# A change to a kernel

A Trainium2 kernel in Tile for eight cores. Each change is traced through the code before it is run; then its result is given, and at the end why.

## The inputs

From the reference program:

~~~python
D_MODEL = 1024
BATCH = 1
SEQ = 512
DEPTH = 2
CHUNK = 64
N_MIXERS = 2
N_SB_LAYERS = (DEPTH + 1) // 2
N_TM_LAYERS = DEPTH // 2
SB_HEADS = 16
SB_HEAD_DIM = D_MODEL // SB_HEADS
SB_QBLOCK = 128
TM_CHUNK = 128
TM_GROUPS = 8
TM_GROUP_DIM = D_MODEL // TM_GROUPS
D_FF = -(-8 * D_MODEL // (3 * 256)) * 256
EPS = 1e-6
kernel_name = "hybrid_stickbreak_tokenmlp_swiglu"
_drawn_inputs = setup_float32
def setup_float32(seed: int = 0) -> dict:
    key = jax.random.key(0)
    ks = jax.random.split(key, 24)
    D = D_MODEL
    def nrm(k, shape, s):
        return jax.random.normal(k, shape, jnp.float32) * s
    return {
        "x": nrm(ks[0], (BATCH, SEQ, D), 1.0),
        "c": nrm(ks[1], (BATCH, D), 1.0),
        "mix_ada_w": nrm(ks[2], (DEPTH, D, 3 * D), 0.5 * D ** -0.5),
        "mix_ada_b": nrm(ks[3], (DEPTH, 3 * D), 0.02),
        "mix_pre_g": 1.0 + nrm(ks[4], (DEPTH, D), 0.02),
        "mix_post_g": 1.0 + nrm(ks[5], (DEPTH, D), 0.02),
        "sb_w_qkv": nrm(ks[6], (N_SB_LAYERS, D, 3 * D), D ** -0.5),
        "sb_w_o": nrm(ks[7], (N_SB_LAYERS, D, D), D ** -0.5),
        "tm_w_in": nrm(ks[8], (N_TM_LAYERS, D, 2 * D), D ** -0.5),
        "tm_ln_g": 1.0 + nrm(ks[9], (N_TM_LAYERS, D), 0.02),
        "tm_w_s": nrm(ks[10], (N_TM_LAYERS, TM_GROUPS, TM_CHUNK, TM_CHUNK), TM_CHUNK ** -0.5),
        "tm_b_s": 1.0 + nrm(ks[11], (N_TM_LAYERS, TM_GROUPS, TM_CHUNK), 0.02),
        "tm_w_out": nrm(ks[12], (N_TM_LAYERS, D, D), D ** -0.5),
        "ffn_ada_w": nrm(ks[13], (DEPTH, D, 3 * D), 0.5 * D ** -0.5),
        "ffn_ada_b": nrm(ks[14], (DEPTH, 3 * D), 0.02),
        "ffn_pre_g": 1.0 + nrm(ks[15], (DEPTH, D), 0.02),
        "ffn_post_g": 1.0 + nrm(ks[16], (DEPTH, D), 0.02),
        "ffn_w_gate": nrm(ks[17], (DEPTH, D, D_FF), D ** -0.5),
        "ffn_w_up": nrm(ks[18], (DEPTH, D, D_FF), D ** -0.5),
        "ffn_w_down": nrm(ks[19], (DEPTH, D_FF, D), D_FF ** -0.5),
    }
def setup_float32(seed=0):
    import zlib
    import numpy as np
    out = dict(_drawn_inputs(seed))
    spreads = {}
    factors = {'mix_pre_g': 5.84,
     'mix_post_g': 6.536,
     'tm_ln_g': 59.49,
     'tm_b_s': 52.241,
     'ffn_pre_g': 5.039,
     'ffn_post_g': 22.288}
    for name, (base, spread) in spreads.items():
        noise = np.random.default_rng([zlib.crc32(name.encode()), seed]).standard_normal(out[name].shape)
        drawn = base * np.exp(spread * noise) if base else spread * noise
        out[name] = __import__('jax').numpy.asarray(drawn.astype(out[name].dtype))
    for name, factor in factors.items():
        out[name] = (out[name] * factor).astype(out[name].dtype)
    return out
def setup_inputs():
    return {k: jnp.asarray(v).astype(jnp.bfloat16) for k, v in setup_float32(0).items()}
~~~

## The kernel

This version passes the check below.

~~~python
import concourse.bass as bass
from concourse import mybir
AF = mybir.ActivationFunctionType
ALU = mybir.AluOpType
AX = mybir.AxisListType
BF = mybir.dt.bfloat16
F32 = mybir.dt.float32
F32R = mybir.dt.float32r
F16 = mybir.dt.float16
ET = mybir.EngineType
C8 = ("core_a", "core_b", "hbm")
GROUPS = [list(range(8))]
EPS = 1e-6
D = 1024
FF = 352
FILL = 0.6
BULK = 3.0
WINDOW = 0.1
LATE = 1.0
PRIO = {"ada": 0.0, "x": 0.0, "fold_v": 0.0, "v0": 0.0, "v1": 0.0, "zeros": 0.0, "vectors": 0.1, "later": 0.4, "later2": 0.4, "mix": 0.4, "att0": 0.0, "att1": 0.1, "loads": 0.5,
        "PG1": 1.0, "GN2": 0.0, "PG2": 1.0, "GN3": 1.0, "PG3": 2.0}
BULKS = [[3.0] * 4 for _ in range(4)]
STAGE = [[0.0, 0.0, 0.0, 0.0], [0.5, 0.5, 0.5, 0.5], [1.0, 1.0, 1.0, 1.0], [1.5, 1.5, 1.5, 1.5]]
HD = BF
FT = [(0, 128), (128, 128), (256, 96)]
HOP = {"PE": 0.25, "ACT": 0.22, "DVE": 0.18, "POOL": 0.1, "SP": 0.0}
def input_shard_spec():
    return {
        "mix_ada_w": (None, None, C8),
        "ffn_ada_w": (None, None, C8),
        "mix_ada_b": (None, C8),
        "ffn_ada_b": (None, C8),
        "sb_w_o": (None, C8, None),
        "tm_w_out": (None, C8, None),
        "ffn_w_gate": (None, None, C8),
        "ffn_w_up": (None, None, C8),
        "ffn_w_down": (None, C8, None),
        "tm_w_s": (None, C8, None, None),
        "tm_b_s": (None, C8, None),
        "tm_ln_g": (None, C8),
    }
class Weaver:
    def __init__(self):
        self.free = {"PE": 3.1, "ACT": 0.0, "DVE": 0.0, "POOL": 0.0, "SP": 0.0, "DMA": 0.0}
        self.ev = {}
        self.prio = dict(PRIO)
        self.bulk = {}
        self.sent = 0.0
        self.live = []
        self.table = None
        self.slots = []
    def level(self, c, stage):
        self.prio[f"c{c}"] = STAGE[c][stage]
        self.bulk[f"c{c}"] = BULKS[c][stage]
    def put(self, slots, t):
        for s in slots:
            s.t = t
            self.slots.append(s)
    def _find(self, n):
        self.slots.sort(key=lambda s: s.t)
        return self.slots[:n] if len(self.slots) >= n else None
    def _take(self, got):
        self.slots = self.slots[len(got):]
        return got
    def spawn(self, gen, name):
        self._step([gen, None, name], None)
    def _step(self, th, value):
        try:
            th[1] = th[0].send(value)
        except StopIteration:
            if th in self.live:
                self.live.remove(th)
            return
        if th not in self.live:
            self.live.append(th)
    def dma(self, t, dur):
        start = max(self.free["DMA"], t)
        self.free["DMA"] = start + dur
        return start + dur
    def _start(self, req):
        t = 0.0
        for w in req[2]:
            if isinstance(w, str):
                if w not in self.ev:
                    return None
                w = self.ev[w]
            t = max(t, w)
        if len(req) > 4:
            f = self._find(req[4])
            if f is None:
                return None
            t = max([t] + [s.t for s in f])
        return t
    def _switch(self, req, name):
        late = LATE if req[0] == "ACT" and len(req) > 3 and req[3] and req[3] != self.table else 0.0
        return late + (self.bulk.get(name, BULK) if len(req) > 3 and req[3] == "bulk" else 0.0)
    def run(self):
        while self.live:
            can = []
            for th in self.live:
                r = self._start(th[1])
                if r is None:
                    continue
                req = th[1]
                if isinstance(req[1], tuple):
                    own = HOP["DVE"] if req[0][0] == "+" else 0.0
                    at = {"DVE": r - own, "ACT": r}
                    e, d = min(zip(req[0].strip("+").split("/"), req[1]),
                               key=lambda a: max(at[a[0]], self.free[a[0]]) + a[1] + HOP[a[0]])
                    r = at[e]
                    req = (e, d) + tuple(req[2:])
                can.append((max(r, self.free[req[0]]), r + self.prio[th[2]] + self._switch(req, th[2]), th, req))
            assert can, "streams wait for each other"
            first = min(c[0] for c in can)
            s, _, th, req = min((c for c in can if c[0] <= first + WINDOW), key=lambda c: c[1])
            two = isinstance(th[1][1], tuple)
            if req[0] == "ACT" and len(req) > 3 and req[3] and req[3] != self.table:
                s = max(s, self.free["ACT"] + 1.3)
            if req[0] == "PE":
                self.idle(s - self.free["PE"])
            self.free[req[0]] = s + req[1]
            if req[0] == "ACT" and len(req) > 3 and req[3]:
                self.table = req[3]
            t = s + req[1] + HOP[req[0]]
            if len(req) > 4:
                t = (t, self._take(self._find(req[4])))
            self._step(th, (t, req[0]) if two else t)
class Slot:
    def __init__(self, tile_):
        self.t = 0.0
        self.f = tile_[:]
        self.b = tile_[:].bitcast(BF)
        self.h = tile_[:].bitcast(F16)
    def x(self, dt):
        return self.h if dt == F16 else self.b
def kernel(tc, ins, outs):
    nc = tc.nc
    out = outs[0]
    W = Weaver()
    with (
        tc.sbuf_pool(name="const", bufs=1) as cp,
        tc.psum_pool(name="ps", bufs=1) as pp,
        nc.allow_low_precision(reason="the sums of squares are rounded once, to the array's fp32r"),
    ):
        W.slots = [Slot(pp.tile([128, 512], F32, name=f"bank{i}")) for i in range(7)]
        warm = pp.tile([128, 512], F32, name="warm")
        made = {}
        def T(name, shape, dt):
            if name not in made:
                made[name] = cp.tile(shape, dt, name=name)
            return made[name]
        pid = nc.sync.partition_id()
        rowa = cp.tile([32, 128], BF, name="rowa")
        nc.vector.memset(rowa[:], 0.0)
        rows = cp.tile([96, 128], BF, name="rows")
        nc.vector.memset(rows[:], 0.0)
        def move(eng, dst, src):
            if eng == "ACT":
                nc.scalar.copy(dst, src)
            else:
                nc.vector.tensor_copy(dst, src)
        def vec_rows(eng, tile_, r0, ap, n):
            eng.dma_start(out=tile_[r0:r0 + n, :], in_=ap.rearrange("l (k f) -> (l k) f", f=128))
        vec_rows(nc.scalar, rowa, 0, ins["c"], 8)
        vec_rows(nc.scalar, rowa, 8, ins["mix_ada_b"], 6)
        vec_rows(nc.scalar, rowa, 16, ins["mix_pre_g"], 16)
        x64 = cp.tile([64, D], BF, name="x64")
        xv = ins["x"][0].rearrange("(tt s i) d -> tt s i d", tt=4, s=8)
        for tt in range(4):
            nc.sync.dma_start(out=x64[16 * tt:16 * tt + 16, :], in_=xv[tt, bass.ds(pid, 1)][0])
        ADA = [("mix_ada_w", 0), ("ffn_ada_w", 0), ("mix_ada_w", 1), ("ffn_ada_w", 1)]
        PRE = [16, 32, 24, 40]
        POST = [16, 48, 24, 56]
        SYNC = mybir.DependencyInfo(mybir.DependencyClass.Sync, mybir.DependencyReason.DATA)
        loads, lend = [], []
        def load(dst, src, us, after=None, t=0.0):
            d = nc.sync.dma_start(out=dst, in_=src)
            if after is not None:
                tc.add_manual_dep(d.ins, after.ins.name, SYNC, reason="load order")
            t = max(t, W.free["SP"])
            if len(loads) >= 7:
                w = 3 if len(loads) < 18 else 1
                tc.add_manual_dep(d.ins, loads[-w].ins.name, SYNC, reason="load window")
                t = max(t, lend[-w])
            W.free["SP"] = t + 0.45
            loads.append(d)
            lend.append(W.dma(t + 0.45, us) + 2.0)
            return lend[-1]
        def load_k(dst, src, us, **kw):
            v = src.rearrange("(k p) f -> p k f", p=128)
            load(dst[:, 0:4], v[:, 0:4], us, **kw)
            return load(dst[:, 4:8], v[:, 4:8], us)
        W.free["SP"] = 3.6
        wa = [cp.tile([128, 8, 384], BF, name=f"wa{a}") for a in range(4)]
        t_wa0 = load_k(wa[0][:], ins["mix_ada_w"][0], 1.2)
        wqkv = cp.tile([128, 8, 3, 128], BF, name="wqkv")
        qv = ins["sb_w_qkv"][0].rearrange("(k p) (n s f) -> n s p k f", p=128, n=3, s=8)
        for n in (1, 0):
            t_wqkv = load(wqkv[:, :, n, :], qv[n, bass.ds(pid, 1)][0], 1.46)
        identf = cp.tile([128, 128], F32, name="identf")
        nc.gpsimd.memset(identf[:], 0.0)
        nc.gpsimd.affine_select(out=identf[:], in_=identf[:], compare_op=ALU.not_equal, fill=1.0,
                                base=0, pattern=[[-1, 128]], channel_multiplier=1)
        ident16 = cp.tile([128, 128], F16, name="ident16")
        nc.vector.tensor_copy(ident16[:], identf[:])
        identr = cp.tile([128, 128], F32R, name="identr")
        nc.vector.tensor_copy(identr[:], identf[:])
        ident = cp.tile([128, 128], BF, name="ident")
        nc.vector.tensor_copy(ident[:], identf[:])
        mhalf = cp.tile([128, 1], F32, name="mhalf")
        nc.gpsimd.memset(mhalf[:], -0.5)
        tri = cp.tile([128, 128], F32, name="tri")
        nc.gpsimd.memset(tri[:], -1.0)
        negones = cp.tile([128, 128], F32R, name="negones")
        nc.vector.tensor_copy(negones[:], tri[:])
        nc.gpsimd.affine_select(out=tri[:], in_=tri[:], compare_op=ALU.is_ge, fill=0.0,
                                base=0, pattern=[[-1, 128]], channel_multiplier=1)
        uneg = cp.tile([128, 128], F32R, name="uneg")
        nc.vector.tensor_copy(uneg[:], tri[:])
        negm = cp.tile([128, 128], BF, name="negm")
        nc.gpsimd.memset(negm[:], -1e30)
        nc.gpsimd.affine_select(out=negm[:], in_=negm[:], compare_op=ALU.is_ge, fill=0.0,
                                base=0, pattern=[[-1, 128]], channel_multiplier=1)
        vec_rows(nc.gpsimd, rows, 16, ins["mix_post_g"], 16)
        vec_rows(nc.gpsimd, rows, 32, ins["ffn_pre_g"], 16)
        vec_rows(nc.gpsimd, rows, 48, ins["ffn_post_g"], 16)
        vec_rows(nc.gpsimd, rows, 64, ins["ffn_ada_b"], 6)
        vec_rows(nc.gpsimd, rows, 70, ins["tm_ln_g"], 1)
        brow = cp.tile([1, 128], BF, name="brow")
        nc.gpsimd.dma_start(out=brow[:], in_=ins["tm_b_s"][0])
        s16 = cp.tile([128, 16], F32, name="s16")
        nc.vector.tensor_reduce(s16[:], identf[:].rearrange("p (r i) -> p i r", r=8), axis=AX.X, op=ALU.add)
        bsum = cp.tile([128, 8, 16], F32R, name="bsum")
        nc.vector.tensor_copy(bsum[:], s16[:].unsqueeze(1).to_broadcast([128, 8, 16]))
        ssel = cp.tile([128, 2, 32], BF, name="ssel")
        nc.vector.memset(ssel[:], 0.0)
        zsel = cp.tile([64, 4, 2, 32], BF, name="zsel")
        nc.vector.memset(zsel[:], 0.0)
        for j in range(2):
            nc.vector.tensor_copy(ssel[:, j, 16 * j:16 * j + 16], s16[:])
            nc.vector.tensor_copy(zsel[:, :, j, 16 * j:16 * j + 16],
                                  identf[0:64, 0:64].rearrange("p (t i) -> p t i", t=4))
        ones1 = cp.tile([1, 128], BF, name="ones1")
        nc.vector.memset(ones1[:], 1.0)
        m0r = cp.tile([128, 8, 3], F32, name="m0r")
        m1r = cp.tile([128, 8, 3], F32, name="m1r")
        m2r = cp.tile([128, 8, 6], F32, name="m2r")
        h0r = [cp.tile([128, 8, 8, 32], F16, name=f"h0r{h}") for h in range(2)]
        hr = [cp.tile([128, 8, 8, 16], BF, name=f"hr{c}") for c in range(4)]
        dr = [cp.tile([128, D], BF, name=f"dr{c}") for c in range(4)]
        sr = [cp.tile([128, 8, 6], F32, name=f"sr{c}") for c in range(4)]
        fr = [cp.tile([128, 8, 128], BF, name=f"fr{c}") for c in range(4)]
        shared = [m0r[:], m1r[:], m2r[:]] + [t[:] for t in h0r + hr + dr + sr + fr]
        wo = cp.tile([128, D], BF, name="wo")
        wgu = [cp.tile([128, 8, 2, FF], BF, name=f"wgu{l}") for l in range(2)]
        wd = [cp.tile([128, 3, D], BF, name=f"wd{l}") for l in range(2)]
        win = cp.tile([128, 8, 2, 128], BF, name="win")
        wsr = cp.tile([128, 128], BF, name="wsr")
        wout = cp.tile([128, D], BF, name="wout")
        with tc.collective(replica_groups=GROUPS, shared_outs=shared, sems=41) as cc:
            sems = iter(cc.sems)
            def send(dst, src, pat, us, kind="repeat", **kw):
                s = next(sems)
                inc = cc.remote_dma_broadcast_einops(dst, src, remote_sem=s, **{kind: pat}, **kw)
                cc.wait_inc(s, inc, acquire=[dst])
                W.sent = max(W.sent, W.free["POOL"] + 0.85) + us
                return W.sent + 0.35
            gA = cp.tile([128, 32], F32, name="gA")
            gT = cp.tile([128, 96], F32, name="gT")
            sc = cp.tile([128, 8, 2], BF, name="sc")
            ms = cp.tile([128, 12], F32, name="ms")
            xr = [cp.tile([128, 128], F32, name=f"xr{c}") for c in range(4)]
            GT = cp.tile([128, 8], F32, name="GT")
            shl = cp.tile([128, 8, 2], BF, name="shl")
            row = {(k, a): cp.tile([128, 128], F32, name=f"{k}{a}") for k in ("PG", "GN") for a in range(4)}
            shift = [None] * 4
            wq16 = cp.tile([128, 8, 3, 128], F16, name="wq16")
            bq = cp.tile([128, 2], F32, name="bq")
            bv = cp.tile([128, 1], F32, name="bv")
            wsT = cp.tile([128, 128], BF, name="wsT")
            bb = cp.tile([128, 128], F32, name="bb")
            qT = cp.tile([128, 512], F32R, name="qT")
            kT = [cp.tile([128, 512], F32R, name=f"kT{i}") for i in range(2)]
            jkt = cp.tile([128, 1], F32, name="jkt")
            vS = cp.tile([128, 4, 128], BF, name="vS")
            def ada_mv(a, t):
                t, sl = yield ("PE", 0.6, [t, "silu_c"], "bulk", 1)
                ps = sl[0].f[:, 0:6].rearrange("p (j e) -> p j e", e=2)
                for j in range(3):
                    for k in range(8):
                        nc.tensor.matmul(ps[:, j, :], wa[a][:, k, j * 128:(j + 1) * 128], sc[:, k, :],
                                         start=(k == 0), stop=(k == 7))
                t = yield ("DVE", 0.27, [t] if a % 2 == 0 else [t, "gT"])
                m3 = T(f"m3{a}", [128, 3], F32)
                b0 = 64 + 3 * (a // 2)
                bsrc = gA[:, 8 + 3 * (a // 2):11 + 3 * (a // 2)] if a % 2 == 0 else gT[:, b0:b0 + 3]
                nc.vector.tensor_tensor(m3[:], ps[:, :, 0], bsrc, ALU.add)
                nc.vector.tensor_tensor(ms[:, 3 * a:3 * a + 3], ps[:, :, 1], m3[:], ALU.add)
                W.put(sl, t)
                return t
            def ada_g(m24, t):
                t = yield ("DVE", 0.2, [t])
                nc.vector.scalar_tensor_tensor(GT[:], m24[:, 8:16], 1.0, gA[:, 16:24], ALU.add, ALU.mult)
                nc.vector.tensor_copy(shl[:, :, 0], m24[:, 0:8])
                t = yield ("DVE", 0.1, [])
                nc.vector.tensor_tensor(shl[:, :, 1], m24[:, 0:8], shl[:, :, 0], ALU.subtract)
                return t
            def ada_rows(a, kind, src, t):
                t = yield ("DVE", 0.34, [t, "gT"])
                pg = T(f"{kind}col{a}", [128, 8], F32)
                if kind == "PG":
                    nc.vector.tensor_tensor(pg[:], src, gT[:, POST[a]:POST[a] + 8], ALU.mult)
                else:
                    nc.vector.scalar_tensor_tensor(pg[:], src, 1.0, (gT if a % 2 else gA)[:, PRE[a]:PRE[a] + 8],
                                                   ALU.add, ALU.mult)
                bc = T(f"bc{kind}{a % 2}", [128, 8, 16], F32R)
                nc.vector.tensor_copy(bc[:], pg[:].unsqueeze(2).to_broadcast([128, 8, 16]))
                t, sl = yield ("PE", 0.1, [t], None, 1)
                ps = sl[0].f
                nc.tensor.matmul(ps[:, 0:128], bc[:].rearrange("p o i -> p (o i)"), identr[:], start=True, stop=True)
                t, e = yield ("DVE/ACT", (0.2, 0.17), [t])
                move(e, row[kind, a][:], ps[:, 0:128])
                W.put(sl, t)
                W.ev[f"{kind}{a}"] = t
            def bias_mv(cols, t):
                sl = None
                for c, (f, m) in enumerate(cols):
                    if sl is None:
                        t, sl = yield ("PE", 0.21, [t], None, 1)
                        ps = sl[0].f[:, 0:2 * len(cols)].rearrange("p (j e) -> p j e", e=2)
                    else:
                        t = yield ("PE", 0.21, [])
                    for k in range(8):
                        nc.tensor.matmul(ps[0:m, c, :], f(k), shl[:, k, :], start=(k == 0), stop=(k == 7))
                return sl, ps, t
            def bias_out(dst, sl, ps, t, groups):
                t = yield ("DVE", 0.1 * len(groups), [t])
                for c0, c1, m in groups:
                    nc.vector.tensor_reduce(dst[0:m, c0:c1], ps[0:m, c0:c1, :], axis=AX.X, op=ALU.add)
                W.put(sl, t)
                return t
            def start():
                jk = [T(f"jk{i}", [64, 512], BF) for i in range(2)]
                ss = T("ss0", [64, 2], F32)
                tA = yield ("ACT", 0.6, [5.6], "exp")
                nc.scalar.activation(jk[0][:], x64[:, 0:512], AF.Square, accum_out=ss[:, 0:1])
                yield ("DVE", 0.65, [5.6])
                nc.vector.scalar_tensor_tensor(jk[1][:], x64[:, 512:1024], 1.0, x64[:, 512:1024], ALU.mult, ALU.mult,
                                               accum_out=ss[:, 1:2])
                t = yield ("DVE", 0.14, [tA])
                v = T("v0", [64, 1], F32)
                nc.vector.tensor_scalar(v[:], ss[:, 0:1], ss[:, 1:2], 1.0 / D, ALU.add, ALU.mult)
                nc.vector.tensor_scalar(v[:], v[:], EPS, None, ALU.add)
                t = yield ("POOL", 0.5, [t])
                r = T("r0", [64, 1], F32)
                nc.gpsimd.tensor_tensor(r[:], v[:], mhalf[0:64], ALU.pow)
                t = yield ("DVE", 0.35, [t])
                xn = T("xn0", [64, D], F16)
                nc.vector.tensor_scalar(xn[:], x64[:], r[:], None, ALU.mult)
                t, sl = yield ("PE", 0.4, [t], None, 1)
                tp = sl[0].h[:, 0:512].rearrange("p (k t) -> p k t", k=8)
                for k in range(8):
                    nc.tensor.transpose(tp[:, k, :], xn[:, k * 128:(k + 1) * 128], ident16[0:64, 0:64])
                hs = T("hs0", [128, 2, 8, 32], F16)
                tA = yield ("DVE", 0.33, [t])
                nc.vector.tensor_copy(hs[:, 0], tp[:, :, 0:32])
                tB = yield ("ACT", 0.3, [t])
                nc.scalar.copy(hs[:, 1], tp[:, :, 32:64])
                W.put(sl, max(tA, tB))
                yield ("POOL", 0.15, [tA])
                W.ev["h0A"] = send(h0r[0][:].rearrange("p r k t -> p r (k t)"),
                                   hs[:, 0].rearrange("p k t -> p (k t)"), "R p f -> S p R f", 1.46)
                yield ("POOL", 0.15, [tB, "m0_sent"])
                W.ev["h0B"] = send(h0r[1][:].rearrange("p r k t -> p r (k t)"),
                                   hs[:, 1].rearrange("p k t -> p (k t)"), "R p f -> S p R f", 1.46)
                W.spawn(load_stream(), "loads")
            def start_ada():
                t, sl = yield ("PE", 0.1, [4.8], None, 1)
                rt = sl[0].b
                nc.tensor.transpose(rt[:, 0:32], rowa[:], ident[0:32, 0:32])
                t = yield ("DVE", 0.3, [t])
                nc.vector.tensor_copy(gA[:], rt[:, 0:32])
                W.put(sl, t)
                ex = cp.tile([128, 8], F32, name="ex")
                nc.vector.tensor_scalar(ex[:], gA[:, 0:8], -1.0, 80.0, ALU.mult, ALU.min)
                t = yield ("ACT", 0.1, [t], "exp")
                nc.scalar.activation(ex[:], ex[:], AF.Exp)
                t = yield ("DVE", 0.9, [t])
                nc.vector.tensor_scalar(ex[:], ex[:], 1.0, None, ALU.add)
                nc.vector.reciprocal(ex[:], ex[:])
                sf = cp.tile([128, 8], F32, name="sf")
                nc.vector.tensor_tensor(sf[:], ex[:], gA[:, 0:8], ALU.mult)
                nc.vector.tensor_copy(sc[:, :, 0], sf[:])
                nc.vector.tensor_tensor(sc[:, :, 1], sf[:], sc[:, :, 0], ALU.subtract)
                W.ev["silu_c"] = t
                t = yield from ada_mv(0, t_wa0)
                yield ("POOL", 0.15, [t])
                t = send(m0r[:], ms[:, 0:3], "R p f -> S p R f", 0.05)
                W.ev["m0_sent"] = t
                m24 = m0r[:].rearrange("p r j -> p (r j)")
                t = yield from ada_g(m24, t)
                W.spawn(fold_qkv(max(t, t_wqkv)), "ada")
                W.spawn(fold_v(t), "fold_v")
                W.spawn(bias_v(t), "fold_v")
                sl, ps, t = yield from bias_mv([((lambda k, n=n: wqkv[:, k, n, :]), 128) for n in range(2)], t)
                t = yield from bias_out(bq, sl, ps, t, [(0, 2, 128)])
                t = yield ("DVE", 0.1, [t])
                nc.vector.tensor_scalar(bq[:, 0:1], bq[:, 0:1], 0.125, None, ALU.mult)
                W.ev["bq"] = t
                yield from ada_rows(0, "PG", m24[:, 16:24], t)
            def fold_qkv(t):
                for k in range(8):
                    yield ("DVE", 0.18, [t])
                    nc.vector.tensor_scalar(wq16[:, k, 0:2].rearrange("p n f -> p (n f)"),
                                            wqkv[:, k, 0:2].rearrange("p n f -> p (n f)"), GT[:, k:k + 1], None,
                                            ALU.mult)
                W.ev["wq16"] = W.free["DVE"] - 0.7
            def fold_v(t):
                for k in range(8):
                    t1, e = yield ("DVE/ACT", (0.12, 0.22), [t, "wv"])
                    if e == "ACT":
                        nc.scalar.activation(wq16[:, k, 2], wqkv[:, k, 2], AF.Copy, scale=GT[:, k:k + 1])
                    else:
                        nc.vector.tensor_scalar(wq16[:, k, 2], wqkv[:, k, 2], GT[:, k:k + 1], None, ALU.mult)
                W.ev["wv16"] = t1
            def bias_v(t):
                yield ("PE", 0.0, [t, "wv"])
                sl, ps, t = yield from bias_mv([((lambda k: wqkv[:, k, 2, :]), 128)], t)
                W.ev["bv"] = yield from bias_out(bv, sl, ps, t, [(0, 1, 128)])
            def zeros():
                yield ("DVE", 0.7, [2.0])
                for i in range(2):
                    z = slice(64 - 64 * i, 128 - 64 * i)
                    nc.vector.tensor_scalar(kT[i][z, :], mhalf[z, 0:1].to_broadcast([64, 512]), 0.0, None, ALU.mult)
            def vectors():
                t, sl = yield ("PE", 0.1, [15.0], None, 1)
                rt = sl[0].b
                nc.tensor.transpose(rt[:, 0:96], rows[:], ident[0:96, 0:96])
                t = yield ("DVE", 0.2, [t])
                nc.vector.tensor_copy(gT[:], rt[:, 0:96])
                W.put(sl, t)
                W.ev["gT"] = t
                t, sl = yield ("PE", 0.64, [20.0], "bulk", 1)
                for c in range(4):
                    o = sl[0].f[:, 128 * c:128 * c + 128]
                    for j in range(2):
                        for q in range(4):
                            nc.tensor.matmul(o[32 * q:32 * q + 32, :], zsel[:, c, j, :],
                                             x64[:, (2 * q + j) * 128:(2 * q + j + 1) * 128],
                                             start=(j == 0), stop=(j == 1), skip_group_check=True)
                t = yield ("DVE", 0.8, [t])
                for c in range(4):
                    nc.vector.tensor_copy(xr[c][:], sl[0].f[:, 128 * c:128 * c + 128])
                W.put(sl, t)
            lt = {}
            def load_stream():
                yield ("SP", 0.0, [])
                trig = cc.last_trigger
                W.ev["wv"] = load(wqkv[:, :, 2, :], qv[2, bass.ds(pid, 1)][0], 1.46, after=trig, t=W.free["POOL"] + 1.0)
                W.ev["wa1"] = load_k(wa[1][:], ins[ADA[1][0]][ADA[1][1]], 1.2)
                load(wo[:], ins["sb_w_o"][0], 0.8)
                def ffn(l):
                    for n, nm in ((0, "ffn_w_gate"), (1, "ffn_w_up")):
                        v = ins[nm][l].rearrange("(k p) f -> p k f", p=128)
                        load(wgu[l][:, 0:4, n, :], v[:, 0:4], 1.1)
                        t = load(wgu[l][:, 4:8, n, :], v[:, 4:8], 1.1)
                    W.ev[f"wgu{l}"] = t
                    for f, (f0, fm) in enumerate(FT):
                        t = load(wd[l][0:fm, f, :], ins["ffn_w_down"][l, f0:f0 + fm, :], 0.8)
                    W.ev[f"wd{l}"] = t
                ffn(0)
                wv_ = ins["tm_w_in"][0].rearrange("(k p) (n s f) -> n s p k f", p=128, n=2, s=8)
                for n in range(2):
                    t = load(win[:, :, n, :], wv_[n, bass.ds(pid, 1)][0], 1.46)
                W.ev["win"] = t
                W.ev["wsr"] = load(wsr[:], ins["tm_w_s"][0, 0], 0.2)
                for a in (2, 3):
                    W.ev[f"wa{a}"] = load_k(wa[a][:], ins[ADA[a][0]][ADA[a][1]], 1.2)
                load(wout[:], ins["tm_w_out"][0], 0.8)
                ffn(1)
            def later():
                t = yield from ada_mv(1, "wa1")
                W.prio["later"] = PRIO["later2"]
                yield ("POOL", 0.15, [t])
                t = send(m1r[:], ms[:, 3:6], "R p f -> S p R f", 0.05)
                m24 = m1r[:].rearrange("p r j -> p (r j)")
                shift[1] = m24[:, 0:8]
                W.ev["sh1"] = t
                yield from ada_rows(1, "GN", m24[:, 8:16], t)
                W.spawn(ada_rows(1, "PG", m24[:, 16:24], t), "PG1")
                yield from ada_mv(2, "wa2")
                t = yield from ada_mv(3, "wa3")
                yield ("POOL", 0.15, [t])
                t = send(m2r[:], ms[:, 6:12], "R p f -> S p R f", 0.07)
                t = yield ("DVE", 0.15, [t])
                m2 = cp.tile([128, 2, 8, 3], F32, name="m2")
                nc.vector.tensor_copy(m2[:], m2r[:].rearrange("p r (a j) -> p a r j", a=2))
                for a in (2, 3):
                    mm = m2[:, a - 2].rearrange("p r j -> p (r j)")
                    shift[a] = mm[:, 0:8]
                    W.ev[f"sh{a}"] = t
                    W.spawn(ada_rows(a, "GN", mm[:, 8:16], t), f"GN{a}")
                    W.spawn(ada_rows(a, "PG", mm[:, 16:24], t), f"PG{a}")
                W.prio["later"] = PRIO["mix"]
                t, sl = yield ("PE", 0.1, ["wsr"], None, 1)
                ps = sl[0].b
                nc.tensor.transpose(ps[:, 0:128], wsr[:], ident[:])
                t = yield ("DVE", 0.3, [t])
                nc.vector.tensor_copy(wsT[:], ps[:, 0:128])
                nc.vector.memset(wsT[64:128, 0:64], 0.0)
                W.put(sl, t)
                t, sl = yield ("PE", 0.1, [], None, 1)
                ps = sl[0].f
                nc.tensor.matmul(ps[:, 0:128], ones1[:], brow[:], start=True, stop=True)
                t = yield ("DVE", 0.2, [t])
                nc.vector.tensor_copy(bb[:], ps[:, 0:128])
                W.ev["mix"] = t
                W.put(sl, t)
            BANKS = [[[(0, 0, 256, 0), (1, 128, 128, 256)]],
                     [[(0, 256, 256, 0), (1, 256, 256, 256)], [(2, 256, 256, 0), (3, 384, 128, 256)]]]
            def attention(h):
                hs = slice(h * 256, h * 256 + 256)
                t0 = f"h0{'AB'[h]}"
                mov = [h0r[h][:, :, k, :].rearrange("p r (t i) -> p t r i", t=2) for k in range(8)]
                tq, sq = [], {}
                for n in (1, 0):
                    for kk in (0, 4):
                        if n not in sq:
                            t, sq[n] = yield ("PE", 0.52, [t0, "wq16"], "bulk" if h else None, 1)
                        else:
                            t = yield ("PE", 0.52, [], "bulk" if h else None)
                        for k in range(kk, kk + 4):
                            nc.tensor.matmul(sq[n][0].f[:, 0:256], wq16[:, k, n, :], mov[k],
                                             start=(k == 0), stop=(k == 7))
                    tq.append(t)
                W.spawn(values(h, t0, mov), f"v{h}")
                tk = yield ("DVE", 0.78, [tq[0], "bq"])
                for i in range(2):
                    pr = slice(64 * i, 64 * i + 64)
                    nc.vector.tensor_scalar(kT[i][pr, hs], sq[1][0].f[pr, 0:256], bq[pr, 1:2], None, ALU.add)
                W.put(sq[1], tk)
                tq = yield ("ACT", 0.36, [tq[1], "bq"])
                nc.scalar.activation(qT[:, hs], sq[0][0].f[:, 0:256], AF.Identity, scale=0.125, bias=bq[:, 0:1])
                W.put(sq[0], tq)
                W.ev[f"qkv{h}"] = max(tq, tk)
                res = {}
                for i in range(2):
                    res[i] = []
                    for bank in BANKS[h]:
                        t, sz = yield ("PE", 0.4, [max(tq, tk), f"qkv{h - 1}" if h else 0.0], None, 1)
                        z = sz[0].f
                        first = True
                        for (s, c0, w, off) in bank:
                            nc.tensor.matmul(z[:, off:off + w], kT[i][:, s * 128:(s + 1) * 128], qT[:, c0:c0 + w],
                                             start=first, stop=False, skip_group_check=True)
                            first = False
                            if s * 128 >= c0:
                                d = off + s * 128 - c0
                                nc.tensor.matmul(z[:, d:d + 128], ident[:], negm[:], start=False, stop=False,
                                                 skip_group_check=True)
                        wt = bank[-1][2] + bank[-1][3]
                        key = f"{h}{i}{bank[0][0]}"
                        L = T(f"L{key}", [128, 512], F32R)
                        W.spawn(softplus(h, key, z, L, wt, t), f"att{h}")
                        res[i].append((z, L, wt, bank, f"L{key}", sz, key))
                exps = []
                for i in range(2):
                    blocks = [(r[0], r[1]) + b + (r[4], m) for m, r in enumerate(res[i]) for b in r[3]]
                    for j, (z, L, s, c0, w, off, t, m) in enumerate(blocks):
                        later_ = blocks[j + 1:]
                        n = w + sum(b[4] for b in later_)
                        t = yield ("PE", n / 1900, [t] + [b[6] for b in later_])
                        nc.tensor.matmul(z[:, off:off + w], uneg[:], L[:, off:off + w], start=False,
                                         stop=not later_, skip_group_check=True)
                        for e, (z2, L2, s2, t2, w2, off2, _, _) in enumerate(later_):
                            nc.tensor.matmul(z[:, off + t2 - c0:off + t2 - c0 + w2], negones[:], L2[:, off2:off2 + w2],
                                             start=False, stop=(e == len(later_) - 1), skip_group_check=True)
                        if j + 1 == len(blocks) or blocks[j + 1][7] != m:
                            z, L, wt, bank, _, sz, key = res[i][m]
                            a = T(f"a{key}", [128, 512], BF)
                            exps.append((i, m, a, wt, bank, f"a{key}"))
                            W.spawn(exp(key, z, a, wt, sz, t, h == 0 and i == 1), f"att{h}")
                so = None
                for i, m, a, wt, bank, ready in exps:
                    if so is None:
                        t, so = yield ("PE", 0.03 + wt / 1350, [ready, f"vS{h}"], None, 1)
                        o = so[0].f
                    else:
                        t = yield ("PE", 0.03 + wt / 1350, [ready, f"vS{h}"])
                    for e, (s, c0, w, off) in enumerate(bank):
                        c0 -= 256 * h
                        nc.tensor.matmul(o[64 * i:64 * i + 64, c0:c0 + w], vS[:, s, 64 * i:64 * i + 64],
                                         a[:, off:off + w], start=(m == 0 and e == 0),
                                         stop=(m == len(res[i]) - 1 and e == len(bank) - 1), skip_group_check=True)
                os_ = T(f"os{h}", [128, 256], BF)
                for c in range(2):
                    t2, e = yield ("DVE/ACT", (0.2, 0.17), [t])
                    move(e, os_[:, c * 128:c * 128 + 128], o[:, c * 128:c * 128 + 128])
                    W.ev[f"os{2 * h + c}"] = t2
                    W.level(2 * h + c, 0)
                    W.spawn(chain(2 * h + c, os_[:, c * 128:c * 128 + 128], f"os{2 * h + c}"), f"c{2 * h + c}")
                W.put(so, t2)
            def values(h, t0, mov):
                sv = None
                for kk in range(0, 8, 2):
                    if kk:
                        t = yield ("PE", 0.25, [], "bulk")
                    else:
                        t, sv = yield ("PE", 0.25, [t0, "wv16"], "bulk", 1)
                    for k in range(kk, kk + 2):
                        nc.tensor.matmul(sv[0].f[:, 0:256], wq16[:, k, 2, :], mov[k], start=(k == 0), stop=(k == 7))
                vT = T(f"vT{h}", [128, 256], BF)
                t = yield ("DVE", 0.39, [t, "bv"])
                nc.vector.tensor_scalar(vT[:], sv[0].f[:, 0:256], bv[:], None, ALU.add)
                W.put(sv, t)
                t, sv = yield ("PE", 0.15, [t], None, 1)
                vt = sv[0].b[:, 0:256].rearrange("p (c d) -> p c d", c=2)
                for c in range(2):
                    nc.tensor.transpose(vt[:, c, :], vT[:, c * 128:(c + 1) * 128], ident[:])
                t, e = yield ("DVE/ACT", (0.2, 0.27), [t])
                move(e, vS[:, 2 * h:2 * h + 2, :], vt)
                W.put(sv, t)
                W.ev[f"vS{h}"] = t
            def softplus(h, key, z, L, wt, t):
                W.ev[f"L{key}"] = yield ("ACT", 0.2 + wt / 1830, [t, "expA"] if h else [t], "softplus")
                nc.scalar.activation(L[:, 0:wt], z[:, 0:wt], AF.Softplus)
            def exp(key, z, a, wt, sz, t, last):
                t = yield ("ACT", 0.2 + wt / 1830, [t], "exp")
                nc.scalar.activation(a[:, 0:wt], z[:, 0:wt], AF.Exp)
                W.put(sz, t)
                W.ev[f"a{key}"] = t
                if last:
                    W.ev["expA"] = t
            def partial(a, c, lhs, rhs, t):
                part = T(f"part{c}", [128, D], BF)
                sl = []
                for f, (l_, ready) in enumerate(lhs):
                    last = f == len(lhs) - 1
                    for n in range(2):
                        if not f:
                            t1, s1 = yield ("PE", 0.26, [ready, t], None if last else "bulk", 1)
                            sl += s1
                        else:
                            t1 = yield ("PE", 0.26, [ready], None if last else "bulk")
                        nc.tensor.matmul(sl[n].f, l_, rhs(f, n), start=(f == 0), stop=last)
                        if last:
                            W.spawn(part_copy(a, c, n, part, sl[n], t1), f"c{c}")
                yield ("POOL", 0.15, [f"p{a}{c}0", f"p{a}{c}1"])
                return send(dr[c][:], part[:], "R (S i) c -> S (R i) c", 0.73, "rearrange")
            def part_copy(a, c, n, part, s, t):
                h = slice(512 * n, 512 * n + 512)
                t, e = yield ("DVE/ACT", (0.6, 0.48), [t])
                move(e, part[:, h], s.f)
                W.put([s], t)
                W.ev[f"p{a}{c}{n}"] = t
            def rstd(c, ss, st, t):
                t = yield ("PE", 0.05, [t])
                nc.tensor.matmul(st, bsum[:].rearrange("p o i -> p (o i)"), ss, start=True, stop=True,
                                 skip_group_check=True)
                v = T(f"v_{c}", [128, 1], F32)
                t = yield ("DVE", 0.07, [t])
                nc.vector.tensor_scalar(v[:], st, 1.0 / D, EPS, ALU.mult, ALU.add)
                r = T(f"r_{c}", [128, 1], F32)
                t = yield ("POOL", 0.5, [t])
                nc.gpsimd.tensor_tensor(r[:], v[:], mhalf[:], ALU.pow)
                return r, t
            def post(a, c, x, t, xdt=F32):
                t, sy = yield ("PE", 0.22, [t], None, 1)
                y = sy[0].f
                for j in range(2):
                    for q in range(4):
                        nc.tensor.matmul(y[32 * q:32 * q + 32, 0:128], ssel[:, j, :],
                                         dr[c][:, (2 * q + j) * 128:(2 * q + j + 1) * 128],
                                         start=(j == 0), stop=(j == 1), skip_group_check=True)
                ss = T(f"ss_{c}", [128, 2], F32R)
                jk = T(f"jc{c}", [128, 128], BF)
                t1 = yield ("ACT", 0.27, [t])
                nc.scalar.activation(jk[:], y[:, 0:128], AF.Square, accum_out=ss[:, 0:1])
                yg = T(f"yg_{c}", [128, 128], F32)
                yield ("DVE", 0.2, [t, f"PG{a}"])
                nc.vector.tensor_tensor(yg[:], y[:, 0:128], row["PG", a][:], ALU.mult)
                r, t = yield from rstd(c, ss[:, 0:1], y[:, 128:129], t1)
                xn = T(f"xc{c}{xdt}", [128, 128], xdt)
                t = yield ("DVE", 0.26, [t])
                nc.vector.scalar_tensor_tensor(xn[:], yg[:], r[:], x, ALU.mult, ALU.add)
                if a == 3:
                    W.put(sy, t)
                return xn, sy, ss, t
            def norm_send(a, c, x, sy, ss, t):
                jk = T(f"jc{c}", [128, 128], BF)
                t, e = yield ("+DVE/ACT", (0.27, 0.3), [t])
                if e == "ACT":
                    nc.scalar.activation(jk[:], x[:], AF.Square, accum_out=ss[:, 1:2])
                else:
                    nc.vector.scalar_tensor_tensor(jk[:], x[:], 1.0, x[:], ALU.mult, ALU.mult, accum_out=ss[:, 1:2])
                r, t = yield from rstd(c, ss[:, 1:2], sy[0].f[:, 129:130], t)
                W.put(sy, t)
                xn = T(f"xn_{c}", [128, 128], HD)
                t = yield ("DVE", 0.26, [t, f"GN{a}"])
                nc.vector.scalar_tensor_tensor(xn[:], x[:], r[:], row["GN", a][:], ALU.mult, ALU.mult)
                t, sl = yield ("PE", 0.1, [t], None, 1)
                tv = sl[0].x(HD)[:, 0:128]
                nc.tensor.transpose(tv, xn[:], (ident16 if HD == F16 else ident)[:])
                hs = T(f"hs_{c}", [128, 128], BF)
                t = yield ("DVE", 0.2, [t, f"sh{a}"])
                nc.vector.tensor_tensor(hs[:].rearrange("p (o i) -> p o i", o=8), tv.rearrange("p (o i) -> p o i", o=8),
                                        shift[a].unsqueeze(2).to_broadcast([128, 8, 16]), ALU.add)
                W.put(sl, t)
                yield ("POOL", 0.15, [t])
                return send(hr[c][:].rearrange("p r k i -> p r (k i)"), hs[:], "R p f -> S p R f", 0.73)
            def ffn(l, c, a, t):
                lhs = []
                def act(f, fm, sl, at, t):
                    ps = sl[0].f
                    gh = T(f"gh{c}{f}", [128, 128], F32)
                    th = T(f"th{c}{f}", [128, 128], F32)
                    if "table" not in made:
                        made["table"] = 1
                        yield ("ACT", 0.1, [], "gelu")
                        nc.scalar.activation(jkt[:], mhalf[:], AF.Gelu_apprx_tanh)
                    tt = yield ("ACT", 0.17, [t], "gelu")
                    nc.scalar.activation(th[0:fm], ps[0:fm, 0:128], AF.Tanh, scale=0.5)
                    t2 = yield ("DVE", 0.2, [tt])
                    nc.vector.scalar_tensor_tensor(gh[0:fm], th[0:fm], 1.0, ps[0:fm, 0:128], ALU.add, ALU.mult)
                    tt = yield ("DVE", 0.2, [t2])
                    nc.vector.scalar_tensor_tensor(at[0:fm], ps[0:fm, 128:256], 0.5, gh[0:fm], ALU.mult, ALU.mult)
                    W.put(sl, tt)
                    W.ev[f"act{l}{c}{f}"] = tt
                for f, (f0, fm) in enumerate(FT):
                    sl = None
                    for n in range(2):
                        for kk in (0, 4):
                            if sl is None:
                                t1, sl = yield ("PE", 0.265, [t, f"wgu{l}"], "bulk", 1)
                                ps = sl[0].f
                            else:
                                t1 = yield ("PE", 0.265, [], "bulk")
                            for k in range(kk, kk + 4):
                                nc.tensor.matmul(ps[0:fm, n * 128:(n + 1) * 128], wgu[l][:, k, n, f0:f0 + fm],
                                                 hr[c][:, :, k, :], start=(k == 0), stop=(k == 7))
                    at = T(f"act{c}{f}", [128, 128], BF)
                    lhs.append((at[0:fm, :], f"act{l}{c}{f}"))
                    W.spawn(act(f, fm, sl, at, t1), f"c{c}")
                return (yield from partial(a, c, lhs,
                                           lambda f, n: wd[l][0:FT[f][1], f, n * 512:(n + 1) * 512], W.ev[f"wd{l}"]))
            def gate(c, sl, t):
                uT = T(f"uT_{c}", [128, 128], BF)
                t = yield ("ACT", 0.17, [t], "gelu")
                nc.scalar.activation(uT[:], sl[0].f[:, 0:128], AF.Gelu_apprx_tanh)
                W.put(sl, t)
                W.ev[f"uT{c}"] = t
            def token_mix(c, t):
                tt, sl = {}, {}
                for n in (1, 0):
                    for kk in (0, 4):
                        if kk:
                            tt[n] = yield ("PE", 0.265, [], "bulk")
                        else:
                            _, sl[n] = yield ("PE", 0.265, [t, "win"], "bulk", 1)
                        for k in range(kk, kk + 4):
                            nc.tensor.matmul(sl[n][0].f[:, 0:128], win[:, k, n, :], hr[c][:, :, k, :],
                                             start=(k == 0), stop=(k == 7))
                    if not n:
                        W.spawn(gate(c, sl[0], tt[0]), f"c{c}")
                vT = T(f"vTm_{c}", [128, 128], BF)
                t = yield ("ACT", 0.17, [tt[1]], "gelu")
                nc.scalar.activation(vT[:], sl[1][0].f[:, 0:128], AF.Gelu_apprx_tanh)
                W.put(sl[1], t)
                t, sg = yield ("PE", 0.1, [t], None, 1)
                vg = sg[0].b[:, 0:128]
                nc.tensor.transpose(vg, vT[:], ident[:])
                st = T(f"bst_{c}", [128, 6], F32)
                t = yield ("DVE", 0.2, [t])
                nc.vector.bn_stats(st[:], vg)
                yield ("POOL", 0.15, [t])
                t = send(sr[c][:], st[:], "R p f -> S p R f", 0.07)
                mv = T(f"mv_{c}", [128, 2], F32)
                t = yield ("DVE", 0.32, [t])
                nc.vector.bn_aggr(mv[:], sr[c][:])
                ve = T(f"ve_{c}", [128, 1], F32)
                nc.vector.tensor_scalar(ve[:], mv[:, 1:2], EPS, None, ALU.add)
                rv = T(f"rv_{c}", [128, 1], F32)
                t = yield ("POOL", 0.5, [t])
                nc.gpsimd.tensor_tensor(rv[:], ve[:], mhalf[:], ALU.pow)
                vn = T(f"vn_{c}", [128, 128], BF)
                t = yield ("DVE", 0.25, [t])
                nc.vector.tensor_scalar(vn[:], vg, mv[:, 0:1], rv[:], ALU.subtract, ALU.mult)
                W.put(sg, t)
                t, sl = yield ("PE", 0.1, [t, "mix"], None, 1)
                sv = sl[0].f
                nc.tensor.matmul(sv[:, 0:128], vn[:], wsT[:], start=True, stop=True)
                t1 = T(f"t1_{c}", [128, 128], F32)
                t = yield ("DVE", 0.3, [t])
                nc.vector.scalar_tensor_tensor(t1[:], sv[:, 0:128], gT[:, 70:71], bb[:], ALU.mult, ALU.add)
                W.put(sl, t)
                ys = T(f"ys_{c}", [128, 128], BF)
                uT = T(f"uT_{c}", [128, 128], BF)
                W.ev[f"ys{c}"] = yield ("DVE", 0.3, [t, f"uT{c}"])
                nc.vector.tensor_tensor(ys[:], t1[:], uT[:], ALU.mult)
                return (yield from partial(2, c, [(ys[:], f"ys{c}")], lambda f, n: wout[:, n * 512:(n + 1) * 512], 0.0))
            def chain(c, o, t):
                t = yield from partial(0, c, [(o, t)], lambda f, n: wo[:, n * 512:(n + 1) * 512], 0.0)
                x, sy, ss, t = yield from post(0, c, xr[c][:], t)
                W.level(c, 1)
                t = yield from norm_send(1, c, x, sy, ss, t)
                t = yield from ffn(0, c, 1, t)
                x, sy, ss, t = yield from post(1, c, x[:], t)
                W.level(c, 2)
                t = yield from norm_send(2, c, x, sy, ss, t)
                t = yield from token_mix(c, t)
                x, sy, ss, t = yield from post(2, c, x[:], t)
                W.level(c, 3)
                t = yield from norm_send(3, c, x, sy, ss, t)
                t = yield from ffn(1, c, 3, t)
                x, sy, ss, t = yield from post(3, c, x[:], t, BF)
                yield ("POOL", 0.15, [t])
                t = send(fr[c][:], x[:], "R (o i) f -> S (R i) o f", 0.73, sizes={"o": 8, "i": 16})
                yield ("SP", 0.0, [t])
                nc.sync.dma_start(out=out[0, 128 * c:128 * c + 128, :], in_=fr[c][:].rearrange("p o f -> p (o f)"))
            def idle(us):
                for _ in range(int(us * FILL / 0.066)):
                    nc.tensor.matmul(warm[:, 0:128], ident[:], ident[:], start=True, stop=True)
            W.idle = idle
            with tc.manual_schedule(engines={ET.PE, ET.Activation, ET.DVE, ET.Pool, ET.SP}):
                W.spawn(start_ada(), "ada")
                W.spawn(start(), "x")
                W.spawn(zeros(), "zeros")
                W.spawn(vectors(), "vectors")
                W.spawn(later(), "later")
                W.spawn(attention(0), "att0")
                W.spawn(attention(1), "att1")
                W.run()
~~~

## The check

Each version is built for the chip and then run in the instruction-level simulator with its race detector on. The run must end, and the outputs must be finite and agree with the reference within bounds. A version can fail by a data race, a semaphore race, a deadlock, NaN or inf, wrong values, a read of memory that it has not written, or a refusal by the build. The simulator fills memory that was never written with NaN and refuses most reads of bytes that still belong to an earlier tile. Tile gives a tile its slot at its first write; tiles of one tag take their slots in the order in which the code first writes them, while other ready work may be reordered; a deadlock over slots is found when the kernel is built. The race detector takes semaphore waits and drains, with what follows from them, as order. Queue order serves between TensorE's matmuls and transposes, except in the row-tile case below; on another engine it does not order a compute instruction's write after an earlier compute instruction's read, whatever the distance. It also counts as data races, when nothing orders them, two engines on one PSUM bank and 32-partition quadrant, reads included; two matmuls from different row tiles of one tiling mode into one bank and quadrant; and two Pool instructions in which different Q7 cores both read or both write the same 16 partitions, the cores being counted from each operand's start partition. A wait on an engine's compute instruction covers its earlier compute instructions. Most reads of SBUF or PSUM bytes last written under another tensor's name are refused, padding included.

## Change 1, to the kernel above

~~~diff
--- before.py
+++ after.py
@@ -14,13 +14,13 @@
 D = 1024
 FF = 352
 FILL = 0.6
-BULK = 3.0
-WINDOW = 0.1
-LATE = 1.0
-PRIO = {"ada": 0.0, "x": 0.0, "fold_v": 0.0, "v0": 0.0, "v1": 0.0, "zeros": 0.0, "vectors": 0.1, "later": 0.4, "later2": 0.4, "mix": 0.4, "att0": 0.0, "att1": 0.1, "loads": 0.5,
-        "PG1": 1.0, "GN2": 0.0, "PG2": 1.0, "GN3": 1.0, "PG3": 2.0}
-BULKS = [[3.0] * 4 for _ in range(4)]
-STAGE = [[0.0, 0.0, 0.0, 0.0], [0.5, 0.5, 0.5, 0.5], [1.0, 1.0, 1.0, 1.0], [1.5, 1.5, 1.5, 1.5]]
+BULK = 6.84
+WINDOW = 0.07
+LATE = 10.56
+PRIO = {"ada": -6.54, "x": 4.28, "fold_v": -12.89, "v0": 1.2, "v1": -2.99, "zeros": -2.79, "vectors": 14.73, "later": -2.01, "later2": -5.66,
+        "mix": 0.77, "att0": -40.79, "att1": 24.74, "loads": 10.27, "PG1": 2.23, "GN2": 14.94, "PG2": -13.19, "GN3": -12.72, "PG3": 8.51}
+BULKS = [[25.47, 44.22, -19.3, 35.59], [58.31, 38.19, 34.86, 59.0], [14.81, 34.45, 30.48, 8.89], [129.56, 10.76, 15.16, 0.56]]
+STAGE = [[-16.14, -1.1, 3.36, 7.77], [-1.97, 6.09, -19.61, 10.2], [-19.87, 11.11, -14.89, -8.46], [-7.88, 3.94, 4.76, 0.88]]
 HD = BF
 FT = [(0, 128), (128, 128), (256, 96)]
 HOP = {"PE": 0.25, "ACT": 0.22, "DVE": 0.18, "POOL": 0.1, "SP": 0.0}
@@ -179,7 +179,7 @@
                 tc.add_manual_dep(d.ins, after.ins.name, SYNC, reason="load order")
             t = max(t, W.free["SP"])
             if len(loads) >= 7:
-                w = 3 if len(loads) < 18 else 1
+                w = 3 if len(loads) < 16 else 2 if len(loads) < 20 else 1
                 tc.add_manual_dep(d.ins, loads[-w].ins.name, SYNC, reason="load window")
                 t = max(t, lend[-w])
             W.free["SP"] = t + 0.45
@@ -452,6 +452,7 @@
                 for c in range(4):
                     nc.vector.tensor_copy(xr[c][:], sl[0].f[:, 128 * c:128 * c + 128])
                 W.put(sl, t)
+                W.ev["xr"] = t
             lt = {}
             def load_stream():
                 yield ("SP", 0.0, [])
@@ -469,13 +470,13 @@
                         t = load(wd[l][0:fm, f, :], ins["ffn_w_down"][l, f0:f0 + fm, :], 0.8)
                     W.ev[f"wd{l}"] = t
                 ffn(0)
+                for a in (2, 3):
+                    W.ev[f"wa{a}"] = load_k(wa[a][:], ins[ADA[a][0]][ADA[a][1]], 1.2)
                 wv_ = ins["tm_w_in"][0].rearrange("(k p) (n s f) -> n s p k f", p=128, n=2, s=8)
                 for n in range(2):
                     t = load(win[:, :, n, :], wv_[n, bass.ds(pid, 1)][0], 1.46)
                 W.ev["win"] = t
                 W.ev["wsr"] = load(wsr[:], ins["tm_w_s"][0, 0], 0.2)
-                for a in (2, 3):
-                    W.ev[f"wa{a}"] = load_k(wa[a][:], ins[ADA[a][0]][ADA[a][1]], 1.2)
                 load(wout[:], ins["tm_w_out"][0], 0.8)
                 ffn(1)
             def later():
@@ -681,7 +682,7 @@
                 nc.vector.tensor_tensor(yg[:], y[:, 0:128], row["PG", a][:], ALU.mult)
                 r, t = yield from rstd(c, ss[:, 0:1], y[:, 128:129], t1)
                 xn = T(f"xc{c}{xdt}", [128, 128], xdt)
-                t = yield ("DVE", 0.26, [t])
+                t = yield ("DVE", 0.26, [t] if a else [t, "xr"])
                 nc.vector.scalar_tensor_tensor(xn[:], yg[:], r[:], x, ALU.mult, ALU.add)
                 if a == 3:
                     W.put(sy, t)
~~~

### Trace

1. Hunks in order.
   - (a) `BULK`, `WINDOW`, `LATE`, `PRIO`, `BULKS` and `STAGE` take new numbers. They steer which stream the Weaver emits next, and so which bank `_take` hands out, which engine a `DVE/ACT` request gets and how many warm matmuls `idle` emits.
   - (b) The load window takes `w` = 3 below 16 loads, 2 below 20, else 1.
   - (c) `vectors` sets `W.ev["xr"] = t` after the `xr` copies.
   - (d) The loads of `wa[2]` and `wa[3]` move before `win` and `wsr`.
   - (e) `post` waits for `"xr"` when `a == 0`.
   - No buffer, shape, tag or semaphore is added.

2. Hunk (a), names. `run` reads `self.prio[th[2]]`. The spawned names are ada, x, zeros, vectors, later, att0, att1, fold_v, v0, v1, loads, PG1, GN2, PG2, GN3, PG3 and c0 to c3. All but the last four are in the new `PRIO`. `W.level(2 * h + c, 0)` sets c0 to c3 before each `W.spawn(chain(...))`. `later` reads `PRIO["later2"]` and `PRIO["mix"]`, both present. `BULKS` and `STAGE` are 4 by 4. No KeyError arises.

3. The real risk of (a) is a reader emitted before its writer, because Tile can only depend on an earlier write. Each shared tile therefore needs an event or a forced order.
   - `row["PG",a]`: `yield ("DVE", 0.2, [t, f"PG{a}"])`. `row["GN",a]`: `f"GN{a}"`. `shift[a]`: `f"sh{a}"`, set after `shift[a]` is assigned.
   - `wq16`: `W.ev["wq16"]` and `W.ev["wv16"]` are set after the eighth emission. `bq` and `bv` have events.
   - `wsT` and `bb`: "mix". `gT[:, 70:71]` in `token_mix` follows "mix", which `later` reaches only after `ada_mv(1)` waited for "gT".

4. Does `kT`'s zero half, which has no event, still come first? `zeros` starts at `max(2.0, free DVE 0.0)` = 2.0. The other startable requests begin at 4.8 (`start_ada`), 5.6 (`start`) and 15.0 (`vectors`); the attentions wait for h0A and h0B, and `later` waits for "wa1". With `WINDOW` 0.07 only `zeros` is eligible, whatever its key. It is the first emission, so the matmuls on `kT[i]` follow it.

5. `xr` had no event, and `vectors` is now at 14.73 plus bulk 6.84 from r = 20.0, a key above 41. Against att0 at -40.79 and c0 at -16.14 it could be pushed behind `post(0)`. Hunk (e) makes the first `xr` read wait for "xr", set after all four copies. `post` with a = 1, 2 or 3 receives the previous `xn`. The starvation has no data consequence.

6. `wo` and `wout` have no event: `partial(0, c, ..., 0.0)`. They are emitted by `load_stream`, now at priority 10.27. Its one yield is `("SP", 0.0, [])`, so its start is `free["SP"]`, a few microseconds. A high key delays it only while another request starts no more than 0.07 above the minimum; as the others advance, it becomes the sole eligible one. Moreover `values` needs "wv16", which needs "wv", set by `load_stream`. `so` waits for `vS{h}`, and every chain starts after `so`. All the loads go out in one resumption, so `wo`, `wd` and `wout` precede every chain. `W.ev[f"wd{l}"]` exists when indexed.

7. `vS` in attention 1: its output matmuls read `vS[:, s]` for s = 0 to 3 but wait only for `vS1`, while v0 is 1.2 and v1 is -2.99. Can `values(1)` finish and attention 1 read blocks 0 and 1 before `values(0)` wrote them?
   - The first matmul also needs `a1..`, which needs softplus of h = 1, which waits for "expA" from h = 0's exp. That chain does not include `vS0`, so the order rests on keys.
   - `values(0)` has r at h0A or "wv16" and key about r + 1.2 + 6.84. Its later matmul pieces have r = 0.
   - Attention 1's output request has an r several ACT passes later, plus 24.74. Between the two lie its z matmuls, softplus, the triangular matmuls and exp, all behind attention 0's. Whenever both want PE, `values(0)` has the lower key by far; att0's -40.79 work is finite.
   - `values(0)`'s DVE and transpose steps compare the same way. The order holds by a wide margin, though not by an event.

8. Slots: can seven banks be held in a circle, tripping `assert can`? The large holders are attention 1's four z banks, waiting for "expA". Attention 0 needs two z banks and `values` one each.
   - The dangerous state is four z of h = 1, one z of h = 0 and two `sv` waiting for "bv". `bias_v` needs only "wv" and t, at -12.89, while `values` needs "wv16", eight folds later, so "bv" is obtained first. Attention 0 at -40.79 also takes its z banks ahead of att1 at 24.74, which additionally waits for `qkv0`.
   - `sq` banks wait for "bq": two per half at most, plus two `sv`, is six, leaving one for `bias_mv`.
   - Later, four chains hold at most one bank each across a wait (`sy` for PG or "xr", `sl` for "sh", or the first half of `partial`, or `sl[1]` in `token_mix`). Four of seven leaves banks for `later`, `ada_rows` and `vectors`. With four z banks of h = 1 and chains 0 and 1 live, one bank still remains, and attention 1 no longer waits, since "expA" is set. No circle is found.

9. Bank reuse after reordering: slots are seven separate PSUM tiles, and `W.put` comes after the last reader's emission; for `hs0`, after both copies. A later writer is thus emitted after those readers, and Tile serializes same-bank accesses of two engines. Where DVE and ACT read one bank (`os_`, or `y` in `post`), the same tracking applies.

10. Cross-core reuse: `dr[c]` is rewritten at a = 1. A peer sends that only after `hr` from all eight cores, and each core's `hs` depends on its reads of `dr[c]`. `hr[c]` is rewritten only after `dr` from all cores, which needs all reads of `hr` (uT included, through `ys`). These are data chains independent of priority. Sends: 2 + 3 + 4·(4 + 3 + 1 + 1) = 41, matching `sems=41`, one each. All cores emit the same order.

11. Hunks (b) and (d): `load` at count 16 uses `loads[-2]`, which exists; the edges only point backwards on SP. `wa2`, `wa3`, `win` and `wsr` keep their events and distinct tiles, so the move changes arrival times and, through the events' values, the emission order, but each reader still comes after its load. The Trainium skill's DMA page says issue order on a queue does not order completions, and here no load depends on that: each consumer depends on its own tile. The output DMAs on SP come after all loads, so an SP wait for `fr` blocks no weight.

12. Weighing: the numbers look like a tuned order, and the `xr` read, which such an order exposes, received an event. The riskiest access is that read in `post(0)`, closed by `[t] if a else [t, "xr"]`. Next is `vS` blocks 0 and 1, held by key order only. The forecast is a pass, with a small remainder for an unseen emission order or a slot circle.

Verdict before the run: it passes the check (chance of passing: 87 in 100).

### Result

The version passed the check.

## Why change 1 passed

A near version read memory that it had not written, or went out of bounds:

~~~text
concourse.bass_interp.WorkerFailure: Worker process crashed during simulation: 1 (exit code 1), 2 (exit code 1), 4 (exit code 1), 6 (exit code 1), 7 (exit code 1), 8 (exit code 1)
Worker 1 raised RuntimeError: Attempt to read data for sbuf tensor xr0_211 (id: 62) accessed memory that's uninitialized
(The other workers' errors are in this exception's `raised`, and on stderr.)
~~~

From that version to this one (the hunks that bear on the fault; 3 others are left out):

~~~diff
--- before.py
+++ after.py
@@ -15,11 +15,11 @@
 FF = 352
 FILL = 0.6
-BULK = 7.15
-WINDOW = 0.0
-LATE = 7.84
-PRIO = {"ada": 4.14, "x": -0.32, "fold_v": -2.02, "v0": -2.76, "v1": 1.91, "zeros": 8.81, "vectors": 2.99, "later": 0.93, "later2": -3.17,
-        "mix": -8.51, "att0": -10.53, "att1": 3.18, "loads": 3.16, "PG1": 0.36, "GN2": 2.53, "PG2": 9.12, "GN3": 1.81, "PG3": -1.35}
-BULKS = [[-9.03, -13.07, 16.45, 28.91], [2.92, 1.61, -9.74, 9.88], [18.64, 6.19, -15.68, 2.35], [7.44, 7.02, 5.5, 15.72]]
-STAGE = [[-8.94, -7.46, -5.5, 3.42], [-1.81, 0.96, 7.08, 15.22], [4.21, 4.06, 2.37, 0.68], [10.84, 0.62, 6.15, 1.33]]
+BULK = 6.84
+WINDOW = 0.07
+LATE = 10.56
+PRIO = {"ada": -6.54, "x": 4.28, "fold_v": -12.89, "v0": 1.2, "v1": -2.99, "zeros": -2.79, "vectors": 14.73, "later": -2.01, "later2": -5.66,
+        "mix": 0.77, "att0": -40.79, "att1": 24.74, "loads": 10.27, "PG1": 2.23, "GN2": 14.94, "PG2": -13.19, "GN3": -12.72, "PG3": 8.51}
+BULKS = [[25.47, 44.22, -19.3, 35.59], [58.31, 38.19, 34.86, 59.0], [14.81, 34.45, 30.48, 8.89], [129.56, 10.76, 15.16, 0.56]]
+STAGE = [[-16.14, -1.1, 3.36, 7.77], [-1.97, 6.09, -19.61, 10.2], [-19.87, 11.11, -14.89, -8.46], [-7.88, 3.94, 4.76, 0.88]]
 HD = BF
 FT = [(0, 128), (128, 128), (256, 96)]
@@ -453,4 +453,5 @@
                     nc.vector.tensor_copy(xr[c][:], sl[0].f[:, 128 * c:128 * c + 128])
                 W.put(sl, t)
+                W.ev["xr"] = t
             lt = {}
             def load_stream():
@@ -682,5 +683,5 @@
                 r, t = yield from rstd(c, ss[:, 0:1], y[:, 128:129], t1)
                 xn = T(f"xc{c}{xdt}", [128, 128], xdt)
-                t = yield ("DVE", 0.26, [t])
+                t = yield ("DVE", 0.26, [t] if a else [t, "xr"])
                 nc.vector.scalar_tensor_tensor(xn[:], yg[:], r[:], x, ALU.mult, ALU.add)
                 if a == 3:
~~~

The easiest break was the residual read in `post(0, c, xr[c][:], t)`. Tile can order a read only behind a write already emitted, and the Weaver decides emission order: by key among the requests whose start lies within `WINDOW` of the earliest. `vectors` writes `xr` in its second part, whose key is now at least 20.0 + 14.73 + 6.84 = 41.57, while `att0` adds -40.79 to its start times and `c0` at first -16.14. In the kernel before the change that key was at least 20.0 + 0.1 + 3.0 = 23.1, and only this order kept the copies ahead.

The version closes the read with `W.ev["xr"] = t`, set after all four `tensor_copy` calls, and `[t] if a else [t, "xr"]`: `_start` returns None until the event exists, so no `xr` read is emitted earlier under any keys.

The near version had reordering constants of its own (`vectors` key at least 20.0 + 2.99 + 7.15 = 30.14) and the plain `[t]`. Its message names `xr0_211` as uninitialized. The only reader of `xr[0]` in the code is chain 0's `scalar_tensor_tensor` in `post(0, ...)`, so that read was emitted before `vectors` copied `xr[0]`. The constants differ between the two versions as well, but the event alone closes the read. That such a read fails is stated by the check's text and by that message. The moved `wa` loads and the load window carry their own events and edges, and do not touch `xr`.

On a chip. No chip run of this version is shown, and a pass in the simulator leaves that open.

The trace in hindsight. Step 5 decided it, naming the `xr` read and the event that closes it; the near run confirms that danger. Step 8 is false in "four chains hold at most one bank each across a wait": `partial` called from `ffn` takes two banks at f = 0 and keeps both while f = 1 and 2 wait for `act{l}{c}{f}`. No circle follows, since the `act` streams request only ACT and DVE and ask for no further bank. The two counts built on it, "Four of seven leaves banks" and "one bank still remains", fall with it, since chains that hold two banks each exceed both. Step 8's "leaving one for `bias_mv`" also leaves out the bank that `ada_mv(1)` keeps while it waits for "gT". The count of 41 sends holds. Step 7 rested on key order, not on an event: the result settles that `vS` blocks 0 and 1 were written in time under these constants, and that `assert can` did not fire.

To carry over. When a change retunes the priorities that fix emission order, check each tile shared between streams for an event set after its last write and awaited by its first reader; order that held only by the old keys is not protection.
